# A change to a kernel

A Trainium2 kernel in raw Bass. Each change is traced through the code before it is run; then its result is given, and at the end why.

## The inputs

From the reference program:

~~~python
D_MODEL = 1024
BATCH = 1
SEQ = 512
DEPTH = 1
CHUNK = 64
Q_BLOCK = 128
A_HEADS = 8
A_HEAD_DIM = 64
A_WIDTH = A_HEADS * A_HEAD_DIM
B_HEADS = 8
B_Q_RANK = 256
B_KV_RANK = 128
B_NOPE = 64
B_ROPE = 32
B_V_DIM = 64
B_WIDTH = B_HEADS * B_V_DIM
ROPE_BASE = 10000.0
FFN_HIDDEN = 2816
NORM_EPS = 1e-6
NEG_INF = -1e30
IN_SIZES = (A_WIDTH, A_WIDTH, A_WIDTH, A_HEADS, B_Q_RANK, B_KV_RANK, B_ROPE, D_MODEL, D_MODEL)
IN_WIDTH = 3 * A_WIDTH + A_HEADS + B_Q_RANK + B_KV_RANK + B_ROPE + 2 * D_MODEL
NSA_HEADS = 16
NSA_KV_GROUPS = 2
NSA_HEADS_PER_GROUP = NSA_HEADS // NSA_KV_GROUPS
NSA_HEAD_DIM = 64
CMP_BLOCK = 32
CMP_STRIDE = 16
CMP_HIDDEN = 256
SLC_BLOCK = 64
SLC_TOPN = 16
WINDOW = 512
ROPE_THETA = 500000.0
ROPE_DIM = NSA_HEAD_DIM // 4
FORCED_SCORE = 1.0e4
RET_HEADS = 8
RET_KEY_DIM = 64
RET_VAL_DIM = 128
RET_CHUNK = 128
RET_ROPE_THETA = 10000.0
D_FF = 2816
EPS = 1e-6
GN_EPS = 1e-5
NEG_INF_2 = -1e30
NSA_Q_W = NSA_HEADS * NSA_HEAD_DIM
D_IN = sum(IN_WIDTHS)
def setup_inputs(seed=0):
    out = dict(first_inputs(seed))
    for name, value in second_inputs(seed + 1).items():
        if name != "x":
            out[name + "_2"] = value
    return out
def setup_inputs(seed=0):
    import zlib
    import numpy as np
    out = dict(_drawn_inputs(seed))
    spreads = {}
    factors = {'q_a_norm_g': 8.0,
     'kv_a_norm_g': 6.924,
     'b_gate': 8.0,
     'ffn1_norm_2': 5.867,
     'mix_norm_2': 4.389,
     'cmp_pos_emb_2': 52.201,
     'ret_gn_gain_2': 23.613,
     'ffn2_norm_2': 20.52,
     'final_norm_2': 22.416}
    for name, (base, spread) in spreads.items():
        noise = np.random.default_rng([zlib.crc32(name.encode()), seed]).standard_normal(out[name].shape)
        drawn = base * np.exp(spread * noise) if base else spread * noise
        out[name] = __import__('jax').numpy.asarray(drawn.astype(out[name].dtype))
    for name, factor in factors.items():
        out[name] = (out[name] * factor).astype(out[name].dtype)
    return out
~~~

## The kernel

This version passes the check below. Parts that the changes do not touch are left out, as marked.

~~~python
from contextlib import ExitStack
import numpy as np
import concourse.bass as bass
from concourse import mybir
P = 128
D = 1024
S = 512
KT = D // P
TB = S // P
FF = 2816
FT = FF // P
RING = 4
# ... lines 13 to 37 left out
FIRST = {}
# ... lines 39 to 52 left out
def build_program(nc, stream, xt, cols, tables, rows, decays, pos, w2, out):
    top = ExitStack()
    with top:
# ... lines 56 to 70 left out
        ident = sb("ident", [P, P], F32, 88 * K)
        ones = sb("ones", [P, P], F32, 88 * K + 512)
        col = sb("col", [P, P], F32, 89 * K)
        cumul = sb("cumul", [P, S], F32R, 90 * K)
        bias_tri = sb("bias_tri", [P, S], F32, 92 * K)
        bias_chunk = sb("bias_chunk", [P, S], F32, 94 * K)
        norm_r = sb("norm_r", [P, S], F32, 96 * K)
        small = sb("small", [P, 128], F32, 98 * K)
        w2_sb = sb("w2_sb", [P, 4, P], F32, 99 * K)
        A0 = 101 * K
        N0 = 199 * K
        cumul_raw = sb("cumul_raw", [P, S], F32, 195 * K)
        sq = sb("sq", [P, 2, S], F32, N0)
        squares = sb("squares", [P, 4, S], F32, N0)
        H = S // 2
        HT = KT // 2
        h = sb("h", [P, FT * S], F32, A0)
        scaled_x = sb("scaled_x", [P, KT, S], F32, A0 + 12 * K)
        t_raw = sb("t_raw", [P, 4, HT, H], F32, A0 + 28 * K)
        t_hi = sb("t_hi", [P, 4, HT, H], F32R, A0 + 44 * K)
        t_lo = sb("t_lo", [P, 4, HT, H], F32R, A0 + 60 * K)
        down_hi = sb("down_hi", [P, 4, S], F32R, A0 + 60 * K)
        down_lo = sb("down_lo", [P, 4, S], F32R, A0 + 68 * K)
        s_hi = sb("s_hi", [P, 4, HT * P], F32R, A0 + 76 * K)
        s_lo = sb("s_lo", [P, 4, HT * P], F32R, A0 + 84 * K)
        hid = sb("hid", [P, S], F32, A0 + 92 * K)
        snaps = sb("snaps", [P, 4, H], F32, A0 + 92 * K)
        s_raw = sb("s_raw", [P, 2, 2, HT * P], F32, N0)
        silu = [sb(f"silu{n}", [P, S], F32, at * K) for n, at in enumerate((90, 94))]
        banks = [top.enter_context(nc.psum_tensor(f"bank{b}", [P, S], F32)) for b in range(8)]
        loaded = [sem("w_loaded0"), sem("w_loaded1")]
        split_hi = sem("w_split_hi")
        split_lo = sem("w_split_lo")
        used = sem("chunks_used")
# ... lines 105 to 110 stand in the diff
            c = first + j
            return c // RING + i * (n // RING), c % RING
        def high_part(act, ring, slot, at=slice(0, CW)):
            act.wait_ge(loaded[slot % 2], 32 * ring + 16 * (slot // 2 + 1))
            act.wait_ge(used, RING * ring + (slot + 1))
            nc.scalar.activation(w_hi[:, slot, at], w_raw[:, slot % 2, at], ACT.Copy).then_inc(split_hi, 1)
        def low_part(dve, ring, slot, at=slice(0, CW)):
            dve.wait_ge(split_hi, RING * ring + (slot + 1))
            nc.vector.tensor_tensor(w_lo[:, slot, at], w_raw[:, slot % 2, at], w_hi[:, slot, at],
                                    ALU.subtract).then_inc(split_lo, 1)
        def ahead(part, eng, first, j, i=0, n=0, at=slice(0, CW)):
            if n or first + j + LOOKAHEAD < CHUNKS:
                part(eng, *place(first, j + LOOKAHEAD, i, n), at)
        def apart(eng):
            eng.sem_inc(passed, 1)
        def finished(eng, first, j, i=0, n=0):
            ring, slot = place(first, j, i, n)
            eng.wait_ge(used, RING * ring + (slot + 1 + RING))
        def ready(pe, first, j, i=0, n=0):
            ring, slot = place(first, j, i, n)
            pe.wait_ge(split_lo, RING * ring + (slot + 1))
            return slot
        def mm3(to, a_hi, a_lo, b_hi, b_lo, start=True, stop=True):
            nc.tensor.matmul(to, a_hi, b_hi, start=start, stop=False, skip_group_check=True)
            nc.tensor.matmul(to, a_hi, b_lo, start=False, stop=False, skip_group_check=True)
            return nc.tensor.matmul(to, a_lo, b_hi, start=False, stop=stop, skip_group_check=True)
        def mm2(to, both, first, second, start=True, stop=True):
            nc.tensor.matmul(to, both, first, start=start, stop=False, skip_group_check=True)
            return nc.tensor.matmul(to, both, second, start=False, stop=stop, skip_group_check=True)
        def tile_chunk(slot, to, b_hi, b_lo, at=0, tiles=KT, normed=None):
            order = normed[1] if normed else list(range(tiles))
            for n, k in enumerate(order):
                if normed:
                    nc.tensor.wait_ge(normed[0][0], normed[0][1] - len(order) + n + 1)
# ... lines 145 to 187 left out
            act.wait_ge(gains_made, 3)
            weights = col[:, COLS["weights"]:COLS["weights"] + KT]
            nc.scalar.activation(weights, weights, ACT.Sqrt).then_inc(gains_made, 1)
        ffn_sems = {k: sem(f"ffn_{k}") for k in ("scaled", "silu", "product", "hi", "lo", "x", "done")}
        fin_sems = {k: sem(f"fin_{k}") for k in ("square", "added", "summed", "root", "scaled")}
        fin_out = sem("fin_out")
        fin_r = sb("fin_r", [P, S], F32, A0 + 96 * K)
        joint_sq = sb("joint_sq", [P, S], F32, A0 + 42 * K)
        xg_hi = sb("xg_hi", [P, KT, S], F32R, A0 + 16 * K)
        xg_lo = sb("xg_lo", [P, KT, S], F32R, A0 + 44 * K)
        ffns = [0]
        PLAIN = 4
        SEVENS = FT - PLAIN
        BODIES = SEVENS // 2
        UPPER = slice(HT * P, CW)
        C1, C3, C2, C4 = range(4)
        S2, S1, S3, S4 = range(4)
        S_AT = ((0, 0), (1, 1), (1, 0), (0, 1))
        S_ORDER = (S1, S2, S4, S3)
        SUM_OF = {S1: 1, S3: 2, S2: 3, S4: 4}
        XZY = ((0, 1, 2), (4, 5, 6))
        assert BODIES == KT + 1
        s_first = sb("s_first", [P, 2, 2, HT * P], F32, A0 + 12 * K)
        s_holes = [sb(f"s_holes{g}", [P, HT, S], F32, (56 + 16 * g) * K) for g in range(2)]
        def feed_forward(name, factor, gain, source_done, banks_free, joint=None, closing=None, opened=None):
            first_in, first_down = FIRST[f"{name}_in"], FIRST[f"{name}_down"]
            s, m, f = ffn_sems, norm_sems, fin_sems
            nb = count_up(squared=KT, summed=1, root=1, recip=1, hi=KT, low=KT, added=KT - 1)
            first_one, b = ffns[0] == 0, FT * ffns[0]
            x_before, done_before = KT * ffns[0], (KT - 1) * ffns[0]
            ffns[0] += 1
            N_IN, N_DOWN = 4, 4
            c, c0 = merge_sems, dict(merges)
# ... lines 221 to 229 stand in the diff
                return 8 * i + (c0[k] + 4 + 4 * q + n)
            def snapped(i, q, n):
                return 6 * i + (c0["gate"] + KT + 3 * q + n)
            def combined(i, q, n):
                return 6 * i + (c0["gated"] + 3 * q + n)
            def multiplied(i, q, n):
                return 10 * i + (pb + 5 * q + n)
            def tiles_done(i, q, n=0):
                return 2 * i + (b + 2 + PLAIN + q + n)
            def gate_of(q):
                return 2 * (PLAIN + q)
            def h_tile(i, q, half=None):
                at = (PLAIN + q) * S
                if half is None:
                    return h[:, bass.ds(i * 2 * S + at, S)]
                return h[:, bass.ds(i * 2 * S + (at + half * H), H)]
            def raw_of(n, i, q):
                g, half = S_AT[n]
# ... lines 248 to 253 stand in the diff
                return banks[(3, 7)[n in (S2, S3)]][:].bitcast(F32R)
            SECOND = (4, 5, 6, 7)
            AHEADS = (4, 5, 6, 7)
            DOWN_ORDER = (3, 0, 1, 2, 4, 5, 6, 7)
            total_sq = hid[:]
            lb = count_up(squared=KT, added=KT - 3, summed=1, root=1, recip=1) if closing or opened else None
            ob = count_up(hi=KT, low=KT) if opened else None
            last_bank = banks[2] if opened else banks[0]
            def pe_part(pe):
                slots = []
                for j in range(2):
                    slots.append(ready(pe, first_in, j))
                    if j == 0:
                        pe.wait_ge(s["product"], b + 1)
                        pe.wait_ge(m["hi"], nb["hi"] + banks_free)
                    for k in range(KT):
                        pe.wait_ge(m["hi"], nb["hi"] + max(k + 1, banks_free))
                        w = slice(k * P, (k + 1) * P)
                        nc.tensor.matmul(banks[j][:], w_hi[:, slots[j], w], xn_hi[:, k, :], start=k == 0, stop=False,
                                         skip_group_check=True)
                        nc.tensor.matmul(banks[j][:], w_lo[:, slots[j], w], xn_hi[:, k, :], start=False, stop=False,
                                         skip_group_check=True)
                for j in range(2):
                    for k in range(KT):
                        pe.wait_ge(m["low"], nb["low"] + k + 1)
                        last = nc.tensor.matmul(banks[j][:], w_hi[:, slots[j], k * P:(k + 1) * P], xn_lo[:, k, :],
                                                start=False, stop=k == KT - 1, skip_group_check=True)
                    last.then_inc(used, 1)
                slot = ready(pe, first_in, 2)
                pe.wait_ge(s["product"], b + 2)
                tile_chunk(slot, banks[2][:], xn_hi, xn_lo).then_inc(used, 1)
                slot = ready(pe, first_in, 3)
                for k in range(KT):
# ... lines 287 to 294 left out
                for j in range(4):
                    slot = ready(pe, first_in, 4 + j)
# ... lines 297 to 303 left out
                lower, upper, left, right = slice(0, HT), slice(HT, KT), slice(0, H), slice(H, S)
                a1, a2 = slice(0, HT * P), slice(HT * P, KT * P)
                def seven(i, q):
                    to_x, to_z, to_y = (banks[n][:, 0:H] for n in XZY[q])
                    gate = ready(pe, first_in, gate_of(q), i, N_IN)
                    pe.wait_ge(s["product"], tiles_done(i, q, -1))
                    block(to_x, w_hi[:, gate, a1], w_lo[:, gate, a1], xn_hi[:, lower, left], xn_lo[:, lower, left],
                          stop=False).then_inc(m["scaled"], 1)
                    pe.wait_ge(c["lo"], part_made("lo", i, q, 1))
                    block(to_z, s_hi[:, S1], s_lo[:, S1], t_hi[:, C1], t_lo[:, C1], stop=False).then_inc(m["scaled"], 1)
                    pe.wait_ge(c["lo"], part_made("lo", i, q, 2))
                    pe.wait_ge(c["gate"], snapped(i, q, 1))
                    block(to_x, s_hi[:, S2], s_lo[:, S2], t_hi[:, C2], t_lo[:, C2], False, False).then_inc(m["scaled"], 1)
                    pe.wait_ge(c["lo"], part_made("lo", i, q, 3))
                    pe.wait_ge(c["gate"], snapped(i, q, 2))
                    block(to_z, s_hi[:, S4], s_lo[:, S4], xn_hi[:, upper, right], xn_lo[:, upper, right], False
                          ).then_inc(m["scaled"], 1)
                    pe.wait_ge(c["lo"], part_made("lo", i, q, 4))
                    pe.wait_ge(c["gate"], snapped(i, q, 3))
                    block(to_x, s_hi[:, S3], s_lo[:, S3], t_hi[:, C3], t_lo[:, C3], False, False).then_inc(m["scaled"], 1)
                    block(to_y, w_hi[:, gate, a2], w_lo[:, gate, a2], xn_hi[:, upper, left], xn_lo[:, upper, left]
                          ).then_inc(used, 1)
                    up = ready(pe, first_in, gate_of(q) + 1, i, N_IN)
                    pe.wait_ge(c["gated"], combined(i, q, 2))
                    block(to_x, w_hi[:, up, a2], w_lo[:, up, a2], t_hi[:, C4], t_lo[:, C4], False).then_inc(used, 1)
                with pe.Fori(0, BODIES) as i:
                    for q in range(2):
                        seven(i, q)
# ... lines 332 to 350 left out
                with pe.Fori(0, FT // 4 - 1) as i:
# ... lines 352 to 387 left out
                    end = nc.tensor.matmul(banks[1][:, at], ones[:], norm_r[:, at], start=True, stop=True,
                                           skip_group_check=True)
                end.then_inc(m["summed"], 1)
            def last_sum(pe):
                pe.wait_ge(s["x"], x_before + (3 if opened else 1))
                pe.wait_ge(m["added"], lb["added"] + KT - 3)
                nc.tensor.matmul(last_bank[:], ones[:], total_sq, start=True, stop=False, skip_group_check=True)
                for k in (KT - 2, KT - 1):
                    pe.wait_ge(m["squared"], lb["squared"] + k + 1)
                    end = nc.tensor.matmul(last_bank[:], ones[:], squares[:, k % 4, :], start=False, stop=k == KT - 1,
                                           skip_group_check=True)
                end.then_inc(m["summed"], 1)
            def act_part(act):
                if joint:
                    act.wait_ge(gains_made, 4)
                for k in range(KT):
                    act.wait_ge(source_done[0], source_done[1] + k)
                    nc.scalar.activation(xn_hi[:, k, :], x[:, k, :], ACT.Identity,
                                         scale=col[:, gain + k:gain + k + 1]).then_inc(m["hi"], 1)
                ahead(high_part, act, first_in, 0)
                for k in range(KT):
                    if k == 2:
                        ahead(high_part, act, first_in, 1)
                    if k >= 4:
                        act.wait_ge(m["added"], nb["added"] + max(k - 4, 1))
                    weight = COLS["weights"] + k
                    nc.scalar.activation(squares[:, k % 4, :], x[:, k, :], ACT.Square,
                                         scale=col[:, weight:weight + 1] if joint else 1.0).then_inc(m["squared"], 1)
                ahead(high_part, act, first_in, 2)
                ahead(high_part, act, first_in, 3)
                for k in range(KT):
                    nc.scalar.activation(scaled_x[:, k, :], x[:, k, :], ACT.Identity,
                                         scale=col[:, gain + k:gain + k + 1]).then_inc(c["gate"], 1)
                act.wait_ge(m["summed"], nb["summed"] + 1)
# ... lines 422 to 427 stand in the diff
                def t_high(n, order):
                    act.wait_ge(c["sum"], c0["sum"] + order + 1)
                    nc.scalar.activation(t_hi[:, n], t_raw[:, n], ACT.Copy).then_inc(c["hi"], 1)
                def s_high(n, i, q):
                    act.wait_ge(c["sum"], summed(i, q, SUM_OF[n]))
                    return nc.scalar.activation(part_of(s_hi, n), raw_of(n, i, q), ACT.Copy)
                def s_high_twice(n, i, q):
                    s_high(n, i, q)
# ... lines 436 to 441 stand in the diff
                    x_bank, z_bank, _ = XZY[q]
                    following = (i, 1) if q == 0 else (i + 1, 0)
                    ahead(high_part, act, first_in, gate_of(q), i, N_IN)
                    act.wait_ge(c["gated"], combined(i, q, 0))
                    act.wait_ge(m["scaled"], multiplied(i, q, 1))
                    snap(0, x_bank)
                    ahead(high_part, act, first_in, gate_of(q) + 1, i, N_IN, UPPER if more else slice(0, CW))
                    act.wait_ge(m["scaled"], multiplied(i, q, 2))
                    snap(1, z_bank)
                    if more:
                        if joint and q == 0 and not (isinstance(i, int) and i == 0):
                            act.wait_ge(f["added"], i)
                        s_high_twice(S1, *following)
                    act.wait_ge(m["scaled"], multiplied(i, q, 3))
                    snap(2, x_bank)
                    if more:
                        act.wait_ge(s["product"], tiles_done(i, q))
                        s_high_twice(S2, *following)
                        act.wait_ge(m["scaled"], multiplied(i, q, 4))
                        s_high_twice(S4, *following)
# ... lines 462 to 468 stand in the diff
                            nc.scalar.activation(banks[3][:], x[:, i, :], ACT.Square).then_inc(f["square"], 1)
                    silu_of(q, 4 * i + (2 * (b + PLAIN + q) + 1))
                for t in range(PLAIN):
                    if t == PLAIN - 1:
                        for n in S_ORDER:
                            s_high(n, 0, 0).then_inc(c["hi"], 1)
                    ahead(high_part, act, first_in, AHEADS[t], at=UPPER if t == PLAIN - 1 else slice(0, CW))
# ... lines 476 to 487 stand in the diff
                    act.wait_ge(s["product"], k + (b + 3))
                    nc.scalar.activation(down_hi[:, j % 4, :], h[:, bass.ds(k * S, S)], ACT.Copy).then_inc(s["hi"], 1)
                act.wait_ge(m["scaled"], pb + 5 * SEVENS)
                for j in range(2):
                    down_high(j, j)
                if joint:
                    act.wait_ge(f["summed"], 1)
                    nc.scalar.activation(fin_r[:], banks[7][:], ACT.Sqrt, bias=col[:, COLS["eps"]:COLS["eps"] + 1],
                                         scale=1.0 / D).then_inc(f["root"], 1)
                with act.Fori(0, FT // 4) as i:
                    for j in range(4):
                        ahead(high_part, act, first_down, j, i, N_DOWN)
                        down_high(j + 2, i * 4 + (j + 2))
                last_of_stream(act, high_part)
                if lb:
                    eps = col[:, COLS["eps"]:COLS["eps"] + 1]
                    nc.scalar.activation(small[:, 0:1], eps, ACT.Sqrt)
                    for k in range(KT):
                        act.wait_ge(s["x"], x_before + k + 1)
                        if k >= 4:
                            act.wait_ge(m["added"], lb["added"] + max(k - 4, 1))
                        nc.scalar.activation(squares[:, k % 4, :], x[:, k, :], ACT.Square).then_inc(m["squared"], 1)
                        if opened:
                            nc.scalar.activation(xg_hi[:, k, :], x[:, k, :], ACT.Identity,
                                                 scale=col[:, opened + k:opened + k + 1]).then_inc(m["hi"], 1)
                    if opened:
                        ahead(high_part, act, FIRST["b2_cmp"], 0)
                    act.wait_ge(m["summed"], lb["summed"] + 1)
                    root, of = (norm_r[:], last_bank[:]) if opened else (last_root, banks[0][:, 0:TB])
                    nc.scalar.activation(root, of, ACT.Sqrt, bias=eps, scale=1.0 / D).then_inc(m["root"], 1)
            def stream_down(eng, part):
                with eng.Fori(0, FT // 4) as i:
                    for j in range(4):
                        ahead(part, eng, first_down, j, i, N_DOWN)
            def last_of_stream(eng, part):
                for j in range(FT // 4 * 4, FT):
                    ahead(part, eng, first_down, j)
            def dve_part(dve):
# ... lines 526 to 531 left out
                for j in range(4):
                    ahead(low_part, dve, first_in, j)
# ... lines 534 to 544 left out
                    nc.vector.tensor_tensor(t_lo[:, n], t_raw[:, n], t_hi[:, n], ALU.subtract).then_inc(c["lo"], 1)
                def s_low(n, i, q, hi):
                    dve.wait_ge(c["hi"], part_made("hi", i, q, S_ORDER.index(n) + 1))
                    nc.vector.tensor_tensor(part_of(s_lo, n), raw_of(n, i, q), hi.rearrange("p (a b) -> p a b", b=H),
                                            ALU.subtract).then_inc(c["lo"], 1)
                def joined(to, bank, n):
                    nc.vector.tensor_tensor(to, banks[bank][:, 0:H], snaps[:, n], ALU.add).then_inc(c["gated"], 1)
                def seven(i, q, more):
                    x_bank, z_bank, y_bank = XZY[q]
                    following = (i, 1) if q == 0 else (i + 1, 0)
                    ahead(low_part, dve, first_in, gate_of(q), i, N_IN)
                    ahead(low_part, dve, first_in, gate_of(q) + 1, i, N_IN, UPPER if more else slice(0, CW))
                    if more:
                        s_low(S1, *following, copy_of(S1))
                    dve.wait_ge(m["scaled"], multiplied(i, q, 4))
                    dve.wait_ge(c["gate"], snapped(i, q, 3))
                    joined(silu[q][:, H:S], z_bank, 2)
                    if more:
                        s_low(S2, *following, copy_of(S2))
                    dve.wait_ge(m["scaled"], multiplied(i, q, 5))
                    joined(h_tile(i, q, 1), x_bank, 1)
                    if more:
                        s_low(S4, *following, copy_of(S4))
                    finished(dve, first_in, gate_of(q), i, N_IN)
                    joined(silu[q][:, 0:H], y_bank, 0)
                    dve.wait_ge(c["gated"], combined(i, q, 3))
                    nc.vector.tensor_tensor(silu[q][:], silu[q][:], norm_r[:], ALU.mult).then_inc(s["scaled"], 1)
                    nc.vector.tensor_tensor(h_tile(i, q, 1), h_tile(i, q, 1), norm_r[:, H:S], ALU.mult)
                    if more:
                        s_low(S3, *following, copy_of(S3))
                    finished(dve, first_in, gate_of(q) + 1, i, N_IN)
                    nc.vector.tensor_tensor(h_tile(i, q, 0), banks[x_bank][:, 0:H], norm_r[:, 0:H], ALU.mult
                                            ).then_inc(s["scaled"], 1)
                    gated(h_tile(i, q), q, 4 * i + (2 * (b + PLAIN + q) + 2), 2 * i + (b + PLAIN + q + 1))
                    if joint and q == 1 and not isinstance(i, int):
                        dve.wait_ge(f["square"], i)
                        dve.wait_ge(f["added"], i)
                        nc.vector.tensor_tensor(fin_r[:], banks[3][:], fin_r[:], ALU.add).then_inc(f["added"], 1)
                for t in range(PLAIN):
# ... lines 584 to 586 left out
                    finished(dve, first_in, 2 * t)
                    normed(silu[t % 2][:], first, 0)
                    if t == PLAIN - 1:
                        for n in S_ORDER:
                            s_low(n, 0, 0, s_hi[:, n, :])
                    ahead(low_part, dve, first_in, AHEADS[t], at=UPPER if t == PLAIN - 1 else slice(0, CW))
                    finished(dve, first_in, 2 * t + 1)
# ... lines 594 to 598 left out
                for q in range(2):
                    seven(0, q, True)
                with dve.Fori(1, BODIES - 1) as i:
                    for q in range(2):
                        seven(i, q, True)
                for q in range(2):
                    seven(BODIES - 1, q, q == 0)
# ... lines 606 to 616 left out
                for k in range(KT):
                    if k < KT - 1:
                        dve.wait_ge(s["done"], done_before + k + 1)
                    else:
                        finished(dve, first_down, FT - 1)
# ... lines 622 to 626 left out
                    for k in range(KT):
                        dve.wait_ge(m["hi"], ob["hi"] + k + 1)
                        nc.vector.scalar_tensor_tensor(xg_lo[:, k, :], x[:, k, :], col[:, opened + k:opened + k + 1],
                                                       xg_hi[:, k, :], ALU.mult, ALU.subtract).then_inc(m["low"], 1)
                    ahead(low_part, dve, FIRST["b2_cmp"], 0)
                if opened:
                    dve.wait_ge(m["root"], lb["root"] + 1)
                    nc.vector.reciprocal(norm_r[:], norm_r[:]).then_inc(m["recip"], 1)
                    dve.wait_ge(m["recip"], lb["recip"] + 1)
                if closing:
                    squares_to(dve, KT - 2)
                    dve.wait_ge(m["root"], lb["root"] + 1)
                    nc.vector.reciprocal(last_recip, last_root).then_inc(m["recip"], 1)
                    dve.wait_ge(m["recip"], lb["recip"] + 1)
                    for tb in range(TB):
                        nc.vector.tensor_scalar(norm_r[:, tb * P:(tb + 1) * P], ident[:], last_recip[:, tb:tb + 1], None,
                                                ALU.mult).then_inc(m["recip"], 1)
                    dve.wait_ge(m["summed"], lb["summed"] + 2)
                    for k in range(KT):
                        nc.vector.scalar_tensor_tensor(x[:, k, :], x[:, k, :], col[:, closing + k:closing + k + 1],
                                                       banks[1][:], ALU.mult, ALU.mult).then_inc(fin_out, 1)
            def squares_to(dve, k):
                dve.wait_ge(m["squared"], lb["squared"] + k + 1)
                if k > 1:
                    dve.wait_ge(m["added"], lb["added"] + k - 1)
                nc.vector.tensor_tensor(total_sq, squares[:, 0, :] if k == 1 else total_sq, squares[:, k % 4, :],
                                        ALU.add).then_inc(m["added"], 1)
            def pool_part(pool):
                if first_one:
                    pool.sem_inc(s["lo"], 2)
                pool.wait_ge(m["low"], nb["low"] + KT)
                for k in range(1, KT):
                    pool.wait_ge(m["squared"], nb["squared"] + k + 1)
                    if k > 1:
# ... lines 661 to 680 stand in the diff
                    pool.wait_ge(c["sum"], summed(i, q, 2))
                    nc.gpsimd.tensor_tensor(a11, a22, a11, ALU.subtract).then_inc(c["sum"], 1)
                    pool.wait_ge(c["sum"], summed(i, q, 3))
                    nc.gpsimd.tensor_tensor(a12, a12, a11, ALU.subtract).then_inc(c["sum"], 1)
                pool.wait_ge(c["gate"], c0["gate"] + KT)
                b11, b12 = (scaled_x[:, 0:HT, at:at + H] for at in (0, H))
# ... lines 687 to 693 stand in the diff
                nc.gpsimd.tensor_tensor(t2, b22, t1, ALU.subtract).then_inc(c["sum"], 1)
# ... lines 695 to 711 stand in the diff
                                            ALU.subtract).then_inc(s["lo"], 1)
                for j in range(2):
                    down_low(j, j)
                finished(pool, first_in, 2 * FT - 1)
                with pool.Fori(0, FT // 4) as i:
                    for j in range(4):
                        down_low(j + 2, i * 4 + (j + 2))
            recip_done = (m["recip"], lb["recip"] + 1) if lb else None
            return act_part, pe_part, dve_part, pool_part, (s["x"], x_before + 1), last_sum, recip_done, ob
        parts = []
        def link(eng, s):
            count = [0]
            def step(instruction):
                instruction.then_inc(s, 1)
                count[0] += 1
                eng.wait_ge(s, count[0])
            return step
        def skip(eng):
            pass
        W0 = A0 + 68 * K
        qs_hi = sb("qs_hi", [P, S], F32R, W0)
        qs_lo = sb("qs_lo", [P, S], F32R, W0 + T2)
        ks_hi = sb("ks_hi", [P, S], F32R, W0 + 2 * T2)
        ks_lo = sb("ks_lo", [P, S], F32R, W0 + 3 * T2)
        vs = sb("vs", [P, TB, 2, P], F32R, W0 + 4 * T2)
        q_both, k_mixed, k_own = qs_hi, ks_lo, (ks_hi, qs_lo)
        q_rest = sb("q_rest", [P, S], F32R, 54 * K)
        crossed = sem("att_crossed")
        prob = sb("prob", [P, 2, OFF[TB]], F32, W0 + 6 * T2)
        pt_hi = sb("pt_hi", [P, OFF[TB]], F32R, W0 + 22 * K)
        pt_lo = sb("pt_lo", [P, OFF[TB]], F32R, W0 + 27 * K)
        ident_r = sb("ident_r", [P, P], F32R, A0 + 105 * K)
        tri_r = sb("tri_r", [P, P], F32R, A0 + 105 * K + 512)
# ... lines 745 to 750 left out
        def at_least(eng, s, n, base=0):
            if n > 0:
                eng.wait_ge(s, n + base)
# ... lines 754 to 788 left out
        def attention(q_raw, k_raw, v_raw, y_tile, scale, latent, fg):
# ... lines 790 to 956 left out
            def units_dve(dve, between):
                for h in range(HEADS1):
# ... lines 959 to 973 left out
                    finished(dve, fg, h)
# ... lines 975 to 991 left out
        def mixer1():
# ... lines 993 to 1006 left out
            def made(eng, j, n, tiles, earlier):
                if n < tiles - 1:
                    eng.wait_ge(a["ready"], earlier + n + 1)
                else:
                    finished(eng, fu, j)
# ... lines 1012 to 1118 left out
            def act_part(act):
                for k in range(KT):
                    if k in (0, 4):
                        high_part(act, *place(0, k // 4))
                    if k % 2 == 0:
                        act.wait_ge(x_in[k // 2], 16)
# ... lines 1125 to 1212 left out
            def dve_part(dve):
# ... lines 1214 to 1233 left out
                for j in range(8):
                    if j >= 4:
                        ahead(low_part, dve, fq, j)
                    finished(dve, fq, j)
# ... lines 1238 to 1251 left out
                for j in range(3):
                    ahead(low_part, dve, fc, j)
                    finished(dve, fc, j)
# ... lines 1255 to 1263 left out
                finished(dve, ff, 0)
# ... lines 1265 to 1293 left out
                finished(dve, fv, 3)
# ... lines 1295 to 1396 left out
        gates_in, x_back = [sem(f"gates_in{t}") for t in range(2)], sem("x_back")
        gates_n = [48, 32]
        def m1_temp(T, g):
            return m1_first[:, T, g, :] if T < 2 else m1_more[:, T - 2, g, :]
        def first_gates_to(pool, T):
            pool.dma_start(m1_first[:, T], g1_d[2 * T:2 * T + 2].rearrange("g p s -> p g s")).then_inc(gates_in[T], 16)
        def more_gates_to(pool, T):
            t = T // 2 % 2
            pool.wait_ge(gates_in[1 - t], 32 if T == 6 else 16)
            pool.dma_start(m1_more[:, T - 2:T], g1_d[2 * T:2 * T + 4].rearrange("(t g) p s -> p t g s", g=2)
                           ).then_inc(gates_in[1 - t], 16)
# ... lines 1408 to 1425 left out
        def merge_one():
# ... lines 1427 to 1452 left out
                        pe.wait_ge(att_sems["lo"], atts["lo"])
# ... lines 1454 to 1460 left out
            def act_part(act):
# ... lines 1462 to 1467 left out
                for T in range(KT):
                    ahead(high_part, act, fm, T)
                    act.wait_ge(gates_in[(0, 1, 0, 0, 1, 1, 0, 0)[T]], (16, 16, 32, 32, 32, 32, 48, 48)[T])
# ... lines 1471 to 1479 left out
            def dve_part(dve):
                dve.sem_inc(s["gated"], 4)
                for T in range(KT):
                    ahead(low_part, dve, fm, T)
                    dve.wait_ge(s["gate"], 2 * (T + 1) + c0["gate"])
                    finished(dve, fm, T)
# ... lines 1486 to 1490 left out
                for j in range(KT):
                    ahead(low_part, dve, fo, j)
                    finished(dve, fo, j)
                    nc.vector.tensor_tensor(x[:, j, :], x[:, j, :], banks[j % 4][:], ALU.add).then_inc(s["x"], 1)
            def pool_part(pool):
                pool.sem_inc(s["lo"], 2)
# ... lines 1497 to 1506 left out
                    nc.gpsimd.tensor_tensor(m1_lo[:, T, :], m1_temp(T, 0), m1_hi[:, T, :], ALU.subtract).then_inc(s["lo"], 1)
# ... lines 1508 to 1584 left out
        def mixer2(n_mix2, x_done, last_sum, recip_done, opened):
# ... lines 1586 to 1633 left out
            def cmp_dve(dve):
                dve.wait_ge(*recip_done)
                for kv in range(2):
                    finished(dve, fc, kv)
# ... lines 1638 to 1731 left out
            def act_part(act):
# ... lines 1733 to 1750 left out
                finished(act, fg, 0)
# ... lines 1752 to 1779 left out
            def dve_part(dve):
# ... lines 1781 to 1787 left out
                finished(dve, fv, 1)
# ... lines 1789 to 1793 left out
                for n in range(10):
                    if n == 9:
                        nsa_first[2](dve)
                    if n in (4, 8):
                        kv = n // 4 - 1
                        finished(dve, fm, 2 * n - 1)
# ... lines 1800 to 1804 left out
                    finished(dve, *place_of(n))
# ... lines 1806 to 1834 left out
            def pool_part(pool):
# ... lines 1836 to 1845 left out
                for n in range(10):
# ... lines 1847 to 1872 left out
                    if n == 7:
                        finished(pool, fm, 7)
# ... lines 1875 to 1878 left out
        def sparse_attention(start):
# ... lines 1880 to 2063 left out
            def act_part(act):
# ... lines 2065 to 2095 left out
                def save(U):
# ... lines 2097 to 2099 left out
                    finished(act, fn, U)
# ... lines 2101 to 2207 left out
            def dve_part(dve):
# ... lines 2209 to 2238 left out
                def rotate(i):
                    finished(dve, fn, 4 * i + 1)
# ... lines 2241 to 2297 left out
        def retention(nsa):
# ... lines 2299 to 2381 left out
            def act_part(act):
# ... lines 2383 to 2410 left out
                for h in range(HEADS):
# ... lines 2412 to 2434 left out
                    finished(act, fgm, h)
# ... lines 2436 to 2521 left out
        def merge_two(ret, r_low):
# ... lines 2523 to 2526 left out
            second_n = list(gates_n)
            for t in range(2):
                gates_n[t] += 64
# ... lines 2530 to 2550 left out
            def act_part(act):
# ... lines 2552 to 2554 left out
                for n in range(N):
# ... lines 2556 to 2558 left out
                    act.wait_ge(gates_in[T // 2 % 2], 32 * (T // 4 + 1) + second_n[T // 2 % 2])
# ... lines 2560 to 2570 left out
            def dve_part(dve):
                dve.sem_inc(s["gated"], 4)
                for n in range(N):
# ... lines 2574 to 2577 left out
                    finished(dve, fm, n)
# ... lines 2579 to 2582 left out
                for j in range(KT):
                    ahead(low_part, dve, fo, j)
                    finished(dve, fo, j)
                    nc.vector.tensor_tensor(x[:, j, :], x[:, j, :], banks[j % 4][:], ALU.add).then_inc(s["x"], 1)
            def pool_part(pool):
                pool.sem_inc(s["lo"], 2)
                pool.wait_ge(gm_saved, 16 * KT)
                pool.wait_ge(ga_saved, 16 * KT)
                def second_gates_to(T):
                    t = T // 2 % 2
                    if T >= 4:
                        pool.wait_ge(gates_in[t], 32 + second_n[t])
                    for g, dram in enumerate((ga_d, gm_d)):
                        pool.dma_start(m2_temps[:, T:T + 2, g, :], dram[T:T + 2].rearrange("t p s -> p t s")
                                       ).then_inc(gates_in[t], 16)
# ... lines 2598 to 2621 left out
        def _(sp):
            sp.dma_start(col[:], cols[:, P:2 * P]).then_inc(col_in, 16)
            for piece in range(4):
                if piece % 2 == 0:
                    sp.dma_start(w_raw[:, piece // 2, :], stream[piece // 2]).then_inc(loaded[piece // 2], 16)
                tiles = slice(2 * piece, 2 * piece + 2)
                sp.dma_start(x[:, tiles], xt.rearrange("p (k s) -> p k s", s=S)[:, tiles]).then_inc(x_in[piece], 16)
# ... lines 2629 to 2633 left out
            with sp.Fori(1, CHUNKS // 2) as i:
                for slot in range(2):
                    sp.wait_ge(split_lo, 2 * i + (slot - 1))
                    sp.dma_start(w_raw[:, slot, :], stream[2 * i + slot]).then_inc(loaded[slot], 16)
            if CHUNKS % 2:
                sp.wait_ge(split_lo, CHUNKS - 2)
                sp.dma_start(w_raw[:, 0, :], stream[CHUNKS - 1]).then_inc(loaded[0], 16)
# ... lines 2641 to 2715 left out
def shape_tables():
# ... lines 2717 to 2719 left out
    chunk = np.where((at - (S - P)) // 64 > row // 64, -1e30, 0.0)
    return np.concatenate([cumul, tri, chunk], 1).astype(np.float32)
# ... lines 2722 to 2760 left out
def kernel(**inputs):
# ... lines 2762 to 2765 left out
    data = {
        "stream": np.concatenate(pack_first(a) + pack_second(a)),
# ... lines 2768 to 2782 left out
~~~

## The check

Each version is built for the chip and then run in the instruction-level simulator with its race detector on. The run must end, and the outputs must be finite and agree with the reference within bounds. A version can fail by a data race, a semaphore race, a deadlock, NaN or inf, wrong values, a read of memory that it has not written, or a refusal by the build. The simulator fills memory that was never written with NaN and refuses most reads of bytes that still belong to an earlier tile. The race detector takes semaphore waits and drains, with what follows from them, as order. Queue order serves between TensorE's matmuls and transposes, except in the row-tile case below; on another engine it does not order a compute instruction's write after an earlier compute instruction's read, whatever the distance. It also counts as data races, when nothing orders them, two engines on one PSUM bank and 32-partition quadrant, reads included; two matmuls from different row tiles of one tiling mode into one bank and quadrant; and two Pool instructions in which different Q7 cores both read or both write the same 16 partitions, the cores being counted from each operand's start partition. A wait on an engine's compute instruction covers its earlier compute instructions. Most reads of SBUF or PSUM bytes last written under another tensor's name are refused, padding included.

## Change 1, to the kernel above

~~~diff
--- before.py
+++ after.py
@@ -105,6 +105,7 @@
         consts_in = sem("consts_in")
         consts_made = sem("consts_made")
         x_in, col_in = [sem(f"x_in{n}") for n in range(4)], sem("col_in")
+        raw_in = x_in[2:]
         passed = sem("passed")
         stored = sem("stored")
         def place(first, j, i=0, n=0):
@@ -221,9 +222,7 @@
             for k, n, per in (("sum", 4, 4), ("hi", 4, 4), ("lo", 4, 4), ("gate", KT, 3), ("gated", 0, 3)):
                 merges[k] += n + per * SEVENS
             pb = count_up(scaled=5 * SEVENS)["scaled"]
-            raw_loaded = list(gates_n)
-            for t in range(2):
-                gates_n[t] += 32 * BODIES
+            raw_loaded = 16 + 32 * BODIES * (ffns[0] - 1)
             def summed(i, q, n):
                 return 8 * i + (c0["sum"] + 4 + 4 * q + n)
             def part_made(k, i, q, n):
@@ -248,6 +247,15 @@
                 if q == 0 or (isinstance(i, int) and i == 0):
                     return (s_raw if q == 0 else s_first)[:, g, half, :].rearrange("p (a b) -> p a b", b=H)
                 return s_holes[g][:, 2 * half:2 * half + 2, H:S]
+            def raw_to(eng, i, q):
+                for g in range(2):
+                    chunk = stream[4 * i + (first_in + gate_of(q) + g)]
+                    if q == 0 or (isinstance(i, int) and i == 0):
+                        to = (s_raw if q == 0 else s_first)[:, g].rearrange("p h w -> p (h w)")
+                        eng.dma_start(to, chunk).then_inc(raw_in[q], 16)
+                    else:
+                        eng.dma_start(s_holes[g][:, :, H:S], chunk.rearrange("p (k c) -> p k c", c=H)
+                                      ).then_inc(raw_in[q], 16)
             def part_of(tile, n):
                 return tile[:, n, :].rearrange("p (a b) -> p a b", b=H)
             def copy_of(n):
@@ -422,6 +430,7 @@
                 nc.scalar.activation(norm_r[:], banks[7][:], ACT.Sqrt,
                                      bias=col[:, COLS["eps2" if joint else "eps"]:COLS["eps2" if joint else "eps"] + 1],
                                      scale=1.0 / D).then_inc(m["root"], 1)
+                raw_to(act, 0, 0)
                 def silu_of(t, scaled):
                     act.wait_ge(s["scaled"], scaled)
                     nc.scalar.activation(silu[t][:], silu[t][:], ACT.Silu).then_inc(s["silu"], 1)
@@ -436,6 +445,10 @@
                     act.wait_ge(c["lo"], part_made("lo", i, q, S_ORDER.index(n) - 1))
                     nc.scalar.activation(copy_of(n).rearrange("p (a b) -> p a b", b=H), raw_of(n, i, q), ACT.Copy
                                          ).then_inc(c["hi"], 1)
+                def third_raw(i, q):
+                    of, to = {-1: ((i, 0), (i + 1, 0)), 0: ((i, 1), (i + 1, 1)), 1: ((i + 1, 0), (i + 2, 0))}[q]
+                    act.wait_ge(c["lo"], part_made("lo", *of, 4))
+                    raw_to(act, *to)
                 def snap(n, bank):
                     nc.scalar.activation(snaps[:, n], banks[bank][:, 0:H], ACT.Copy).then_inc(c["gate"], 1)
                 def seven(i, q, more):
@@ -462,7 +475,7 @@
                         act.wait_ge(m["scaled"], multiplied(i, q, 5))
                         s_high_twice(S3, *following)
                     if joint and q == 1 and more:
-                        if isinstance(i, int):
+                        if isinstance(i, int) and i == 0:
                             nc.scalar.activation(fin_r[:], x[:, 0, :], ACT.Square).then_inc(f["added"], 1)
                         else:
                             act.wait_ge(c["lo"], part_made("lo", *following, 3))
@@ -476,12 +489,21 @@
                     if t in (1, 2):
                         for n in range(2 * (t - 1), 2 * t):
                             t_high(n, n)
+                    if t == 2:
+                        raw_to(act, 0, 1)
                     silu_of(t % 2, 2 * t + 2 * b + 1)
+                third_raw(0, -1)
                 for q in range(2):
                     seven(0, q, True)
-                with act.Fori(1, BODIES - 1) as i:
+                    third_raw(0, q)
+                with act.Fori(1, BODIES - 2) as i:
                     for q in range(2):
                         seven(i, q, True)
+                        third_raw(i, q)
+                for q in range(2):
+                    seven(BODIES - 2, q, True)
+                    if q == 0:
+                        third_raw(BODIES - 2, q)
                 for q in range(2):
                     seven(BODIES - 1, q, q == 0)
                 def down_high(j, k):
@@ -661,20 +683,8 @@
                         pool.wait_ge(m["added"], nb["added"] + k - 1)
                     nc.gpsimd.tensor_tensor(total_sq, squares[:, 0, :] if k == 1 else total_sq, squares[:, k % 4, :],
                                             ALU.add).then_inc(m["added"], 1)
-                def raw_to(i, q):
-                    for g in range(2):
-                        chunk = stream[4 * i + (first_in + gate_of(q) + g)]
-                        if q == 0 or (isinstance(i, int) and i == 0):
-                            to = (s_raw if q == 0 else s_first)[:, g].rearrange("p h w -> p (h w)")
-                            pool.dma_start(to, chunk).then_inc(gates_in[q], 16)
-                        else:
-                            pool.dma_start(s_holes[g][:, :, H:S], chunk.rearrange("p (k c) -> p k c", c=H)
-                                           ).then_inc(gates_in[q], 16)
-                def next_raw(i, q):
-                    pool.wait_ge(c["lo"], part_made("lo", i, q, 4))
-                    raw_to(i + 1, q)
                 def sums(i, q):
-                    pool.wait_ge(gates_in[q], 32 * i + (raw_loaded[q] + 32))
+                    pool.wait_ge(raw_in[q], 32 * i + (raw_loaded + 32))
                     a11, a12, a21, a22 = (raw_of(n, i, q) for n in (S2, S4, S3, S1))
                     nc.gpsimd.tensor_tensor(a22, a21, a22, ALU.add).then_inc(c["sum"], 1)
                     nc.gpsimd.tensor_tensor(a21, a11, a21, ALU.subtract).then_inc(c["sum"], 1)
@@ -687,7 +697,6 @@
                 b21, b22 = (scaled_x[:, HT:KT, at:at + H] for at in (0, H))
                 t1, t3, t2, t4 = (t_raw[:, n] for n in range(4))
                 pool.wait_ge(m["added"], nb["added"] + KT - 1)
-                raw_to(0, 0)
                 nc.gpsimd.tensor_tensor(t1, b12, b11, ALU.subtract).then_inc(c["sum"], 1)
                 nc.gpsimd.tensor_tensor(t3, b22, b12, ALU.subtract).then_inc(c["sum"], 1)
                 pool.wait_ge(c["sum"], c0["sum"] + 2)
@@ -695,17 +704,12 @@
                 pool.wait_ge(c["sum"], c0["sum"] + 3)
                 nc.gpsimd.tensor_tensor(t4, b21, t2, ALU.subtract).then_inc(c["sum"], 1)
                 pool.wait_ge(c["sum"], c0["sum"] + 4)
-                raw_to(0, 1)
-                sums(0, 0)
-                finished(pool, first_in, 2 * PLAIN - 1)
-                for q in range(2):
-                    next_raw(0, q)
-                    sums(q, 1 - q)
-                with pool.Fori(1, BODIES - 1) as i:
+                for i in range(2):
                     for q in range(2):
-                        next_raw(i, q)
-                        sums(i + q, 1 - q)
-                sums(BODIES - 1, 1)
+                        sums(i, q)
+                with pool.Fori(2, BODIES) as i:
+                    for q in range(2):
+                        sums(i, q)
                 def down_low(j, k):
                     pool.wait_ge(s["hi"], k + (b + 1))
                     nc.gpsimd.tensor_tensor(down_lo[:, j % 4, :], h[:, bass.ds(k * S, S)], down_hi[:, j % 4, :],
~~~

### Trace

**Step 1. Inventory, in diff order.**
- `raw_in = x_in[2:]`: two existing semaphores get a second use.
- `raw_loaded` becomes the integer `16 + 32 * BODIES * (ffns[0] - 1)`. `gates_n` no longer grows in an FFN.
- `raw_to(eng, i, q)` now stands at FFN level: stream chunks into `s_raw`, `s_first` or `s_holes`, counted on `raw_in[q]`.
- ACT issues `raw_to(act, 0, 0)` after the root activation into `norm_r`.
- `third_raw(i, q)` is a new wait on `c["lo"]` plus a load.
- The joint test becomes `isinstance(i, int) and i == 0`.
- ACT issues `raw_to(act, 0, 1)` at t == 2. The `third_raw` calls are placed, the ACT loop ends at `BODIES - 2`, and body 7 is peeled.
- Pool loses `raw_to` and `next_raw`, and `sums` waits on `raw_in`.
- Pool loses `raw_to(0, 0)`, `raw_to(0, 1)`, the `next_raw` waits on `c["lo"]` and `finished(pool, first_in, 2 * PLAIN - 1)`. The loop of `sums` is rewritten.

**Step 2. Is every chunk pair loaded once?** FT = 22, SEVENS = 18, BODIES = 9. The first loads are (0,0) and (0,1). `third_raw(0,-1)` loads (1,0), `third_raw(0,0)` loads (1,1) and `third_raw(0,1)` loads (2,0). The loop runs i = 1..6. At i = 1 it loads (2,1) and (3,0), at i = 3 (4,1) and (5,0), at i = 6 (7,1) and (8,0). The peeled body 7 at q = 0 loads (8,1). Each q gets bodies 0..8, nine pairs, 288 counts. That matches `32 * BODIES`.

**Step 3. Semaphore values.** SP gives `x_in[2]` and `x_in[3]` 16 each. `ffns[0] += 1` stands above `raw_loaded`, so the first FFN has base 16. `sums(0,0)` waits for 48 = 16 + 32, `sums(1,0)` for 80, `sums(8,1)` for 304 = 16 + 288. The second FFN starts from 304 and waits for 336. The counts agree.

**Step 4. Can another increment meet a wait?** The Trainium skill's "DMA: Bandwidth & Descriptors" page warns that two DMAs in flight on one semaphore can satisfy a partial count. Here Pool waits for the full sum of both DMAs g = 0, 1. The next pair on the same q is issued only after `act.wait_ge(c["lo"], part_made("lo", *of, 4))`. The lo parts follow `c["sum"]` of that body, and that sum follows Pool's wait. As to the old wait for 16 on `x_in`, ACT does it itself in mixer1 before any FFN. No mixed increments appear.

**Step 5. Pool's order of sums.** Before: (0,0), (0,1), (1,0), then (i,1), (i+1,0) for i = 1..7, last (8,1). After: (0,0), (0,1), (1,0), (1,1), then i = 2..8. The sequence is identical, so `summed` = 8i + c0 + 4 + 4q + n holds. Tiles: i = 0, q = 1 selects `s_first`; integer 1 and symbolic i at q = 1 select `s_holes`. `raw_to` chooses alike for targets (1,1), (i+1,1) and (8,1).

**Step 6. Does the load into `s_raw` overwrite squares still being read?** Both start at N0 and span 8 KiB. Pool used to wait for `m["added"]` at KT - 1. ACT now issues after `act.wait_ge(m["summed"], nb["summed"] + 1)`. That count comes from the PE sum over the finished total; its PE lines are left out, but the total exists only after all seven Pool additions. ACT's own square writes were awaited by Pool through `m["squared"]`, so the chain returns to ACT.

**Step 7. `s_first` over `scaled_x`.** `s_first` is A0+12K..20K and `scaled_x` is A0+12K..28K, read by Pool's four t operations. At t == 2 ACT runs `t_high(3, 3)`, which waits for c0["sum"] + 4, the last t operation, and only then `raw_to(act, 0, 1)`. A wait covers Pool's earlier reads. h tiles 6 to 9 share these bytes, but tile 6 is written in body 1, after the lo parts of (0,1).

**Step 8. The removed `finished(pool, first_in, 7)`.** The holes are columns H:S at 56K..64K and 72K..80K, which appear to be the lower right of `xn_hi` and `xn_lo` (their declarations are left out), and the plain tiles read them. The first hole load is `third_raw(0, 0)`, after `seven(0, 0, True)`. That seven waits for `m["scaled"]` at `multiplied(0,0,5)`, raised by PE after the plain matmuls in queue order. In `seven`, PE reads lower left, upper right and upper left only. The hole is free.

**Step 9. Reuse of each raw buffer.** For (i+1,0) into `s_raw`, the readers of (i,0) are Pool, ACT and DVE. The fourth lo part is DVE's S3. `s_low` waits for `c["hi"]`, whose increment in `s_high_twice` sits on the second ACT read and so covers the first. ACT waits for `SUM_OF` 4 in S4, so Pool's last operation is covered. Pool's lost `c["lo"]` waits return through `raw_in`: its next in-place write follows the DMA, which follows those waits. The same holds for (i,1) into the holes.

**Step 10. Deadlock?** `third_raw(0,-1)` needs lo of (0,0). DVE makes it at t = 3 from hi parts that ACT issued earlier in t = 3; Pool's `sums(0,0)` needs only the early load. `third_raw(i,0)` needs lo of (i,1). DVE's S3 in `seven(i,0)` comes before its `finished` of the up chunk and needs hi parts from before ACT's `silu_of`. `third_raw(i,1)` is alike. In body 0, ACT's S1 for (0,1) needs `sums(0,1)`, loaded at t == 2. In body 3, q = 0, S1 for (3,1) needs load (3,1), issued by `third_raw(2,0)`. In body 7, q = 0, load (7,1) came at i = 6; for body 8, load (8,1) follows `seven(7,0)` and is needed in `seven(8,0)`. No cycle forms.

**Step 11. Peeled body 7 in the joint FFN.** With i = 7 an integer, the narrowed test takes the else branch: `x[:, 7, :]` to bank 3 and `f["square"]` to 7. DVE's loop 1..7 waits for `square` at 7. `f["added"]` is 1 from body 0 plus 7 from DVE, 8 in all, and `seven(8, 0)` waits for 8. Without the narrower test body 7 would have gone wrong; the diff handles it.

**Step 12. `gates_in` elsewhere.** Merge one leaves 48 and 32, which is `gates_n`. No FFN adds to them now, so `second_n` = [48, 32] and merge two waits for 80 and 64 at T < 4, from two 16-count DMAs each. These agree.

**Step 13. Is the DMA legal on ACT?** It is HWDGE with no transpose and no accumulate. A cast is SWDGE only; SP already sends `stream` into `w_raw` by HWDGE, the targets here are F32, and the dtypes of `stream` and `w_raw` are in omitted lines. Steps in later dims stay inside a row: [P,4,256] in the hole. Descriptors per engine are far below 65,535. SP and ACT are the allowed pair.

**Step 14. Weighing.** No fault was found. The riskiest access is the load of (1,1) into the holes without Pool's old `finished`; `act.wait_ge(m["scaled"], multiplied(i, q, 5))`, with the lo wait in `third_raw`, closes it. What remains open is in omitted lines: the stream dtype, the PE sum and where `xn_hi` and `xn_lo` lie. The forecast is a pass.

Verdict before the run: it passes the check (chance of passing: 87 in 100).

### Result

The version passed the check. It also gave the right result on a Trainium2 chip.

## Why change 1 passed

A near version deadlocked:

~~~text
DeadlockException: Deadlock detected!
simulate(): machine quiescent with 32 timeline(s) still parked — deadlock:
  core 0 I-14762: parked on SemWait { wait: SyncWait { sync_type: semaphore, id: 131, ant_name: Some("fin_square"), wait_mode: sem_ge_reg, wait_value: None, wait_reg: Some("DVE_DVE_dve_part_fori_14598_i_snap_14601") }, receive_overhead_ns: 11 }
  core 0 I-17886: parked on SemWait { wait: SyncWait { sync_type: semaphore, id: 127, ant_name: Some("ffn_hi"), wait_mode: sem_ge_imm, wait_value: Some(23), wait_reg: None }, receive_overhead_ns: 35 }
[cut]
~~~

From that version to this one:

~~~diff
--- before.py
+++ after.py
@@ -476,5 +476,5 @@
                         s_high_twice(S3, *following)
                     if joint and q == 1 and more:
-                        if isinstance(i, int):
+                        if isinstance(i, int) and i == 0:
                             nc.scalar.activation(fin_r[:], x[:, 0, :], ACT.Square).then_inc(f["added"], 1)
                         else:
~~~

ACT's loop now ends at `BODIES - 2`, so body 7 is traced with Python integer i = 7, while DVE keeps `dve.Fori(1, BODIES - 1)`, i = 1..7. In the joint FFN each DVE trip runs `dve.wait_ge(f["square"], i)`. The line that keeps the pair matched is `if isinstance(i, int) and i == 0:`. ACT's body 7 then takes the else branch, writes `x[:, i, :]` squared to bank 3 and brings `f["square"]` to 7.

The near version tested only `isinstance(i, int)`. Body 7 then repeated the body 0 action, squaring `x[:, 0, :]` into `fin_r` and adding to `f["added"]`. `f["square"]` stopped at 6, from bodies 1..6. The message shows this: I-14762 is parked on `fin_square` with the register of a `dve_part` loop variable. DVE never reaches body 8, so the down stage starves. The `ffn_hi` wait for 23 is likely Pool's `down_low(0, 0)`, `k + (b + 1)` with b = 22. The rule, that a wait needs as many increments as it counts, comes from the code and the message.

The moved loads hold too: `third_raw` waits for the fourth `c["lo"]` part before overwriting a raw buffer, and Pool waits for both DMAs' 32 counts.

The trace in hindsight. The forecast was right. Step 11 decided it: it counted `f["square"]` to 7 and `f["added"]` to 8 and said that without the narrower test body 7 would go wrong, which the near run confirms. Recounted: nine pairs and 288 counts per q, waits 48, 80, 304 and 336, the unchanged order of `sums`, and 80 and 64 in merge two. 

Steps 6, 8 and 13 leaned on left-out lines: the PE sum, where `xn_hi` and `xn_lo` lie, and the dtype of `stream`. The pass settles these for the checker, and the chip run gave the right result.

To carry over. When a loop trip is peeled into Python code, check every `isinstance(i, int)` branch in the body that it now reaches, and recount the semaphores against the other engine's loop that was not peeled.
